# A change to a kernel

A Trainium2 kernel in Tile for eight cores. Each change is traced through the code before it is run; then its result is given, and at the end why.

## The inputs

From the reference program:

~~~python
D_MODEL = 1024
BATCH = 1
SEQ = 1024
DEPTH = 1
CHUNK = 64
N_META = 16
ATTN_HEADS = 8
ATTN_HEAD_DIM = 64
ATTN_WIDTH = ATTN_HEADS * ATTN_HEAD_DIM
Q_BLOCK = 128
SSM_WIDTH = 512
SSM_GROUP = 16
SSM_GROUPS = SSM_WIDTH // SSM_GROUP
SSM_STATE = 64
D_FF = 2816
CONV_WIDTH = 3
RMS_EPS = 1e-6
SPLITS = (ATTN_WIDTH, 2 * ATTN_WIDTH, 3 * ATTN_WIDTH, 3 * ATTN_WIDTH + ATTN_HEADS,
          3 * ATTN_WIDTH + ATTN_HEADS + SSM_WIDTH)
IN_WIDTH = 3 * ATTN_WIDTH + ATTN_HEADS + SSM_WIDTH + 2 * D_MODEL
kernel_name = "hybrid_fox_s5_convffn_meta"
_drawn_inputs = setup_float32
def setup_float32(seed: int = 0) -> dict:
    key = jax.random.key(0)
    ks = jax.random.split(key, 24)
    f32 = jnp.float32
    n = lambda k, shape, s: jax.random.normal(k, shape, f32) * s
    L = DEPTH
    log_dt = jax.random.uniform(ks[13], (L, SSM_GROUPS), f32, math.log(1e-3), math.log(1e-1))
    lam_im = jnp.broadcast_to(math.pi * jnp.arange(SSM_STATE, dtype=f32), (L, SSM_GROUPS, SSM_STATE))
    return {
        "x": jax.random.normal(ks[0], (BATCH, SEQ, D_MODEL), f32),
        "meta_tokens": n(ks[1], (N_META, D_MODEL), 1.0),
        "norm_mix_g": 1.0 + n(ks[2], (L, D_MODEL), 0.02),
        "w_in": n(ks[3], (L, D_MODEL, IN_WIDTH), D_MODEL ** -0.5),
        "b_forget": 2.0 + n(ks[4], (L, ATTN_HEADS), 0.5),
        "w_attn_out": n(ks[5], (L, ATTN_WIDTH, D_MODEL), ATTN_WIDTH ** -0.5),
        "ssm_lambda_re": -0.5 + n(ks[6], (L, SSM_GROUPS, SSM_STATE), 0.01),
        "ssm_lambda_im": lam_im + n(ks[7], (L, SSM_GROUPS, SSM_STATE), 0.01),
        "ssm_b_re": n(ks[8], (L, SSM_GROUPS, SSM_STATE, SSM_GROUP), (2 * SSM_GROUP) ** -0.5),
        "ssm_b_im": n(ks[9], (L, SSM_GROUPS, SSM_STATE, SSM_GROUP), (2 * SSM_GROUP) ** -0.5),
        "ssm_c_re": n(ks[10], (L, SSM_GROUPS, SSM_GROUP, SSM_STATE), SSM_STATE ** -0.5),
        "ssm_c_im": n(ks[11], (L, SSM_GROUPS, SSM_GROUP, SSM_STATE), SSM_STATE ** -0.5),
        "ssm_d": n(ks[12], (L, SSM_WIDTH), 1.0),
        "ssm_log_dt": log_dt,
        "w_glu": n(ks[14], (L, SSM_WIDTH, 2 * D_MODEL), SSM_WIDTH ** -0.5),
        "w_o": n(ks[15], (L, D_MODEL, D_MODEL), D_MODEL ** -0.5),
        "norm_ffn_g": 1.0 + n(ks[16], (L, D_MODEL), 0.02),
        "w_ffn_up": n(ks[17], (L, D_MODEL, 2 * D_FF), D_MODEL ** -0.5),
        "ffn_conv_w": n(ks[18], (L, CONV_WIDTH, 2 * D_FF), CONV_WIDTH ** -0.5),
        "ffn_conv_b": n(ks[19], (L, 2 * D_FF), 0.01),
        "w_ffn_down": n(ks[20], (L, D_FF, D_MODEL), D_FF ** -0.5),
        "norm_final_g": 1.0 + n(ks[21], (D_MODEL,), 0.02),
    }
def setup_float32(seed=0):
    import zlib
    import numpy as np
    out = dict(_drawn_inputs(seed))
    spreads = {}
    factors = {'norm_mix_g': 6.29,
     'ssm_lambda_re': 8.0,
     'ssm_lambda_im': 2.953,
     'ssm_b_re': 4.144,
     'ssm_b_im': 4.179,
     'ssm_c_re': 4.199,
     'ssm_c_im': 4.172,
     'ssm_log_dt': 3.037,
     'norm_ffn_g': 4.012,
     'ffn_conv_b': 8.0,
     'norm_final_g': 2.747}
    for name, (base, spread) in spreads.items():
        noise = np.random.default_rng([zlib.crc32(name.encode()), seed]).standard_normal(out[name].shape)
        drawn = base * np.exp(spread * noise) if base else spread * noise
        out[name] = __import__('jax').numpy.asarray(drawn.astype(out[name].dtype))
    for name, factor in factors.items():
        out[name] = (out[name] * factor).astype(out[name].dtype)
    return out
def setup_inputs():
    return {k: jnp.asarray(v).astype(jnp.bfloat16) for k, v in setup_float32(0).items()}
~~~

## The kernel

This version passes the check below.

~~~python
import math
from concourse import bass, mybir
from concourse.masks import make_identity
BF = mybir.dt.bfloat16
F32 = mybir.dt.float32
ACT = mybir.ActivationFunctionType
ALU = mybir.AluOpType
AX = mybir.AxisListType
D = 1024
L = 1040
NM = 16
KT = 8
CH4 = [(0, 272), (272, 256), (528, 256), (784, 256)]
NF = 22
NRING = 11
NRING2 = 11
EPS = 1e-6
MAGIC = 12582912.0
NEG = -1e30
TILES = [(128 * i, min(128, L - 128 * i)) for i in range(9)]
CH = [(0, 512), (512, 512), (1024, 16)]
R3 = [(0, 3), (3, 3), (6, 2)]
DEP = mybir.DependencyInfo(mybir.DependencyClass.Sync, mybir.DependencyReason.DATA)
def _ins(i):
    return getattr(i, 'ins', i)
def input_shard_spec():
    return {}
def kernel(tc, ins, outs):
    nc = tc.nc
    V, S, G, T, SY = nc.vector, nc.scalar, nc.gpsimd, nc.tensor, nc.sync
    pid = nc.partition_id()
    out = outs[0]
    from contextlib import ExitStack
    es = ExitStack()
    with es:
        sb = es.enter_context(tc.tile_pool(name="sb", bufs=1))
        cur = [sb]
        def tl(shape, dt, name, pool=None, **kw):
            return (pool or cur[0]).tile(shape, dt, name=name, **kw)
        kw = dict(allow_slow_non_contiguous=True)
        gx = tl([128, 2, 8, 130], BF, "gx")
        az = tl([128, 8, 130], BF, "az")
        xnT = tl([128, KT, L], BF, "xnT")
        def ovl(ap2, lo, n):
            a = ap2[:, lo : lo + n]
            return bass.AP(a.tensor, a.offset, [list(a.ap[0]), [128, 8], [1, n]])
        def a2a(dst, src, sem, acq):
            inc = cc.remote_dma_broadcast_einops(dst, src, remote_sem=sem, rearrange="R p S f -> S p R f")
            cc.wait_inc(sem, inc, acquire=[acq])
        ms = tc.manual_schedule()
        ms.__enter__()
        ident = tl([128, 128], BF, "ident")
        make_identity(nc, ident[:])
        ones_f = tl([128, 128], F32, "ones_f")
        V.memset(ones_f[:], 1.0)
        ones_b = tl([128, 128], BF, "ones_b")
        V.memset(ones_b[:], 1.0)
        tri = tl([128, 128], F32, "tri")
        G.affine_select(out=tri[:], in_=ones_f[:], pattern=[[1, 128]], compare_op=ALU.is_ge, fill=0.0, base=0, channel_multiplier=-1)
        zer = tl([128, 128], BF, "zer")
        V.memset(zer[:], 0.0)
        msk = tl([128, 128], BF, "msk")
        G.affine_select(out=msk[:], in_=zer[:], pattern=[[-1, 128]], compare_op=ALU.is_ge, fill=NEG, base=0, channel_multiplier=1)
        epsb = tl([128, 1], F32, "epsb")
        V.memset(epsb[:], EPS)
        idx = tl([128, 147], F32, "idx")
        G.iota(idx[:, 0:9], [[1, 9]], base=0, channel_multiplier=0, allow_small_or_imprecise_dtypes=True)
        G.iota(idx[:, 9:139], [[8, 130]], base=0, channel_multiplier=0, allow_small_or_imprecise_dtypes=True)
        G.iota(idx[:, 139:147], [[-1, 8]], base=7, channel_multiplier=0, allow_small_or_imprecise_dtypes=True)
        x = ins["x"][0]
        meta = ins["meta_tokens"]
        gmr = tl([8, 2, 128], BF, "gmr")
        S.dma_start(out=gmr[:, 0], in_=ins["norm_mix_g"].rearrange("o (k p) -> (o k) p", p=128))
        w_in = ins["w_in"][0].rearrange("(k p) n -> p k n", p=128)
        wall = tl([128, KT, 514], BF, "wall")
        V.memset(wall[:, :, 193:194], 0.0)
        SY.dma_start_transpose(out=xnT[:, :, 16:144], in_=x[0:128, :])
        SY.dma_start_transpose(out=xnT[:, :, 0:16], in_=meta[:, :])
        SY.dma_start_transpose(out=xnT[:, :, 144:272], in_=x[128:256, :])
        for lo, hi in ((256, 512), (512, 768), (768, 1024)):
            SY.dma_start_transpose(out=xnT[:, :, 16 + lo : 16 + hi], in_=x[lo:hi, :])
        for dst, base in ((0, 0), (64, 512), (128, 1024), (194, 1544)):
            S.dma_start(out=wall[:, :, dst : dst + 64], in_=w_in[:, :, bass.ds(pid * 64 + base, 64)])
        S.dma_start(out=wall[:, :, 192:193], in_=w_in[:, :, bass.ds(pid + 1536, 1)], **kw)
        lre = tl([128, 2], BF, "lre")
        lim = tl([128, 2], BF, "lim")
        ldt = tl([128, 2], BF, "ldt")
        bre = tl([128, 2, 16], BF, "bre")
        bim = tl([128, 2, 16], BF, "bim")
        cre = tl([32, 2, 64], BF, "cre")
        cim = tl([32, 2, 64], BF, "cim")
        g4 = bass.ds(pid * 4, 4)
        for h in range(2):
            src = ins["ssm_log_dt"][:, g4].rearrange("o (p g) -> o g p", g=2)[:, h, :]
            G.dma_start(out=ldt[64 * h : 64 * h + 64, :], in_=src.to_broadcast([64, 2]), **kw)
        G.dma_start(out=lre[:], in_=ins["ssm_lambda_re"][0, g4, :].rearrange("(p g) n -> (g n) p", g=2), **kw)
        G.dma_start(out=lim[:], in_=ins["ssm_lambda_im"][0, g4, :].rearrange("(p g) n -> (g n) p", g=2), **kw)
        G.dma_start(out=bre[:], in_=ins["ssm_b_re"][0, g4].rearrange("(p g) n c -> (g n) p c", g=2), **kw)
        G.dma_start(out=bim[:], in_=ins["ssm_b_im"][0, g4].rearrange("(p g) n c -> (g n) p c", g=2), **kw)
        for t, nm in ((cre, "ssm_c_re"), (cim, "ssm_c_im")):
            for p in range(2):
                src = ins[nm][0, bass.ds(pid * 4 + 2 * p, 2)].rearrange("g c n -> c g n")
                SY.dma_start(out=t[16 * p : 16 * p + 16], in_=src, **kw)
        bfg = tl([128, 1], BF, "bfg")
        SY.dma_start(out=bfg[:], in_=ins["b_forget"][:, bass.ds(pid, 1)].to_broadcast([128, 1]), **kw)
        dc1 = tl([32, 2], BF, "dc1")
        SY.dma_start(out=dc1[:], in_=ins["ssm_d"][0, bass.ds(pid * 64, 64)].rearrange("(p h) -> h p", p=2), **kw)
        for j in range(2):
            SY.dma_start(
                out=wall[:, :, 258 + 128 * j : 386 + 128 * j],
                in_=w_in[:, :, bass.ds(pid * 128 + 2056 + 1024 * j, 128)],
            )
        ms.__exit__(None, None, None)
        wat = tl([128, 4, D], BF, "wat")
        wgl = tl([128, 4, 2 * D], BF, "wgl")
        wo = tl([128, 8, D], BF, "wo")
        for h in range(2):
            SY.dma_start(out=wgl[:, 2 * h : 2 * h + 2], in_=ins["w_glu"][0, 256 * h : 256 * h + 256].rearrange("(k p) n -> p k n", p=128))
        SY.dma_start(out=wat[:], in_=ins["w_attn_out"][0].rearrange("(k p) n -> p k n", p=128))
        cvr = tl([44, 4, 128], BF, "cvr")
        SY.dma_start(out=cvr[:, 0:3], in_=ins["ffn_conv_w"][0].rearrange("j (f p) -> f j p", p=128))
        SY.dma_start(out=cvr[:, 3], in_=ins["ffn_conv_b"][0].rearrange("(f p) -> f p", p=128))
        SY.dma_start(out=gmr[:, 1], in_=ins["norm_ffn_g"].rearrange("o (k p) -> (o k) p", p=128))
        gl = tl([128, D], BF, "gl")
        SY.dma_start(out=gl[:], in_=ins["norm_final_g"].rearrange("(o d) -> o d", o=1).to_broadcast([128, D]), **kw)
        for h in range(2):
            SY.dma_start(out=wo[:, 4 * h : 4 * h + 4], in_=ins["w_o"][0, 512 * h : 512 * h + 512].rearrange("(k p) n -> p k n", p=128))
        rg = es.enter_context(tc.tile_pool(name="rg", bufs=NRING))
        w_up = ins["w_ffn_up"][0].rearrange("(k p) n -> p k n", p=128)
        sent = []
        def fetch(o, i):
            d = SY.dma_start(out=o, in_=i)
            if len(sent) >= 2:
                tc.add_manual_dep(_ins(d), _ins(sent[-2]).name, DEP)
            sent.append(d)
        order = []
        for g in range(NF // 2):
            order += [("u", g, 0), ("u", g, 1)] + ([("d", g - 1, 0)] if g else [])
        order.append(("d", NF // 2 - 1, 0))
        wt = {}
        def load(key, pool, name):
            kind, g, h = key
            w = wt[key] = pool.tile([128, 2048], BF, name=name)
            if kind == "u":
                fetch(w[:].rearrange("p (k n) -> p k n", k=KT), w_up[:, :, 2816 * h + 256 * g : 2816 * h + 256 * g + 256])
            else:
                fetch(w[:].rearrange("p (t n) -> p t n", t=2), ins["w_ffn_down"][0, 256 * g : 256 * g + 256, :].rearrange("(t p) n -> p t n", p=128))
        for key in order[0:NRING]:
            load(key, rg, "rg")
        psA = tc.tile_pool(name="psA", bufs=2, space=bass.MemoryType.PSUM)
        ps = psA.__enter__()
        def two():
            return ps.tile([128, 2, 512], F32, name="two")
        def one(dt=F32, w=512):
            return ps.tile([128, w], dt, name="one")
        def other(dt=F32, w=512):
            return ps.tile([128, w], dt, name="other")
        tm_cm = tc.tile_pool(name="tm", bufs=1)
        tm = tm_cm.__enter__()
        cur[0] = tm
        ms = tc.manual_schedule()
        ms.__enter__()
        def flat(t):
            return t[:].rearrange("a b c -> a (b c)")
        def bc(col, n):
            return col.unsqueeze(2).to_broadcast([col.shape[0], 2, n])
        NI = 147
        f2 = [128, 2]
        gmf = tl([128, KT, 2], BF, "gmf")
        lr, li, dt, aa, th, thn, u1, qa, qb, den, qre, qim = (
            tl(f2, F32, n) for n in "lr li dt aa th thn u1 qa qb den qre qim".split()
        )
        mag = tl([128, 2, NI], F32, "mag")
        ang = tl([128, 2, 2, NI], F32, "ang")
        angn = tl([128, 2, 2, NI], F32, "angn")
        sn = tl([128, 2, 2, NI], F32, "sn")
        sink = sn[:, 0, :, 9:139]
        cosk = sn[:, 1, :, 9:139]
        pw = tl([128, 2, 2, 17], F32, "pw")
        npw = tl([128, 2, 2, 17], F32, "npw")
        v1 = pw[:, 0, :, 1]
        bm = tl([128, 2, 2, 2, 16], F32, "bm")
        bmb = tl([128, 2, 2, 32], BF, "bmb")
        cm = tl([128, 2, 2, 2, 16], F32, "cm")
        tb = tl([128, 2, 2, 16], F32, "tb")
        cl = tl([128, 2, 2, 12, 32], BF, "cl")
        bv = tl([128, 2, 2, 8, 32], BF, "bv")
        tt1 = tl([128, 2, 9, 32], F32, "tt1")
        tt2 = tl([128, 2, 9, 32], F32, "tt2")
        q1 = tl([128, L], BF, "q1")
        k1 = tl([128, L], BF, "k1")
        q2 = tl([128, L], BF, "q2")
        k2 = tl([128, L], BF, "k2")
        rsB = tl([128, 1056], F32, "rsB")
        rsT = tl([32, 1056], F32, "rsT")
        rs = tl([128, 9], F32, "rs")
        va = tl([128, 9, 64], BF, "va")
        zf = tl([128, 9], F32, "zf")
        lf = tl([128, 9], F32, "lf")
        l1 = tl([128, 9], F32, "l1")
        bff = tl([128, 1], F32, "bff")
        rsU = tl([128, 260], F32, "rsU")
        ub = tl([128, 2, 260], BF, "ub")
        gt = tl([128, 2, L], BF, "gt")
        azs = tl([128, L], BF, "azs")
        w1 = tl([128, 2, 2, 2, 128], BF, "w1")
        w3 = tl([128, 2, 2, 128], BF, "w3")
        dcf = tl([128, 2], F32, "dcf")
        st = tl([128, 2, 2, 131], BF, "st")
        xs = tl([128, 2, 260], F32, "xs")
        ya, yb, sa, sbt = (tl([128, 2, 130], F32, n) for n in "ya yb sa sbt".split())
        m1, m2, m3, m4 = ang[:, 0, :, 0:130], ang[:, 1, :, 0:130], angn[:, 0, :, 0:130], angn[:, 1, :, 0:130]
        inc_ = tl([128, 10], F32, "inc_")
        ncum = tl([128, 9], F32, "ncum")
        sp = tl([128, 9, 3], BF, "sp")
        nm = tl([128, 10], F32, "nm")
        dmy = tl([128, 1], F32, "dmy")
        dena = tl([128, 10], F32, "dena")
        xlT = sb.tile([128, 8, 130], BF, name="xlT")
        for t, v in ((rs, 1.0), (zf, 0.0), (bm, 0.0), (cm, 0.0)):
            V.memset(t[:], v)
        V.memset(cl[:, :, :, 0:3, :], 0.0)
        V.memset(rsB[0:32, L:1056], 1.0)
        V.memset(inc_[:, 0:1], 0.0)
        V.memset(st[:, :, :, 0:1], 0.0)
        V.memset(q1[64:67, :], 1.0)
        def gain(eng, lo, hi):
            eng.tensor_tensor(wall[:, :, lo:hi], wall[:, :, lo:hi], gmf[:, :, 1:2].to_broadcast([128, KT, hi - lo]), ALU.mult)
        sqs = {}
        def square(c, eng):
            c0, n = CH4[c]
            sqs[c] = tm.tile([128, KT, 272], BF, name="sq", bufs=2)
            a = xnT[:, :, c0 : c0 + n]
            if eng is S:
                S.activation(sqs[c][:, :, 0:n], a, ACT.Square)
            else:
                V.tensor_tensor(sqs[c][:, :, 0:n], a, a, ALU.mult)
        pqs = []
        def proj(c):
            c0, n = CH4[c]
            if c % 2 == 0:
                pqs.append(two())
            pq = pqs[-1][:, c % 2, 0:n]
            for k in range(KT):
                T.matmul(pq, lhsT=wall[:, k, 0:128], rhs=xnT[:, k, c0 : c0 + n], start=(k == 0), stop=(k == KT - 1))
        def ssq(c):
            c0, n = CH4[c]
            pn = (one, other)[c % 2]()
            for k in range(KT):
                T.matmul(pn[:, 0:n], lhsT=ones_b[:], rhs=sqs[c][:, k, 0:n], start=(k == 0), stop=(k == KT - 1))
            S.activation(rsB[:, c0 : c0 + n], pn[:, 0:n], ACT.Abs_reciprocal_sqrt, scale=1.0 / D, bias=epsb[:])
        def rcol(c):
            c0, n = CH4[c]
            a, e = (c0 + 31) // 32 * 32, (c0 + n + 31) // 32 * 32
            if c == 3:
                e = 1024
                V.transpose(rsT[:, 1024:1056], rsB[0:32, 1024:1056])
            V.transpose(rsT[:, a:e], rsB[0:32, a:e])
        qks = {}
        def qmul(c):
            c0, n = CH4[c]
            qks[c] = tm.tile([128, 272], F32, name="qk", bufs=4)
            V.tensor_tensor(qks[c][:, 0:n], pqs[c // 2][:, c % 2, 0:n], rsB[:, c0 : c0 + n], ALU.mult)
        def qcopy(c):
            c0, n = CH4[c]
            S.copy(q1[0:64, c0 : c0 + n], qks[c][0:64, 0:n])
            S.copy(k2[0:64, c0 : c0 + n], qks[c][64:128, 0:n])
        def qsplit(c, eng):
            c0, n = CH4[c]
            sl = slice(c0, c0 + n)
            eng.tensor_tensor(q2[0:64, sl], qks[c][0:64, 0:n], q1[0:64, sl], ALU.subtract)
            eng.tensor_copy(k2[64:128, sl], k2[0:64, sl])
            eng.tensor_tensor(k2[64:128, sl], qks[c][64:128, 0:n], k2[64:128, sl], ALU.subtract)
            eng.tensor_copy(k1[0:64, sl], k2[0:64, sl])
            eng.tensor_copy(q2[64:128, sl], q1[0:64, sl])
        def cpx(dst, m, a, pa, b, pb):
            A = a.rearrange("z p h c -> z p (h c)").unsqueeze(2).to_broadcast([128, 2, m, 32])
            B = b.rearrange("z p h c -> z p (h c)").unsqueeze(2).to_broadcast([128, 2, m, 32])
            G.tensor_tensor(tt1[:, :, 0:m, :], A, pa.unsqueeze(3).to_broadcast([128, 2, m, 32]), ALU.mult)
            G.tensor_tensor(tt2[:, :, 0:m, :], B, pb.unsqueeze(3).to_broadcast([128, 2, m, 32]), ALU.mult)
            G.tensor_tensor(dst, tt1[:, :, 0:m, :], tt2[:, :, 0:m, :], ALU.add)
        gq = []
        def gate_mm(j, c):
            c0, n = CH4[c]
            pg = other()
            for k in range(KT):
                T.matmul(pg[:, 0:n], lhsT=wall[:, k, 258 + 128 * j : 386 + 128 * j], rhs=xnT[:, k, c0 : c0 + n], start=(k == 0), stop=(k == KT - 1))
            gq.append((j, c, pg))
        gss = {}
        def gate_mul(i):
            j, c, pg = gq[i]
            c0, n = CH4[c]
            gs = gss[i] = tm.tile([128, 272], F32, name="gs", bufs=2)
            V.tensor_tensor(gs[:, 0:n], pg[:, 0:n], rsB[:, c0 : c0 + n], ALU.mult)
        def gate_act(i):
            j, c, pg = gq[i]
            c0, n = CH4[c]
            S.activation(gt[:, j, c0 : c0 + n], gss[i][:, 0:n], ACT.Tanh, scale=0.5)
        pt = one(BF, 1024)
        T.transpose(pt[:, 0:8], gmr[:, 0], ident[0:8, 0:8])
        V.tensor_scalar(gmf[:, :, 0], pt[:, 0:8], 0.125, None, ALU.mult)
        V.tensor_copy(gmf[:, :, 1], pt[:, 0:8])
        S.activation(dt[:], ldt[:], ACT.Exp)
        wqk = wall[:, :, 0:128].rearrange("a k (h c) -> a k h c", h=2)
        V.tensor_tensor(wqk, wqk, gmf[:].unsqueeze(3).to_broadcast([128, KT, 2, 64]), ALU.mult)
        V.tensor_copy(lr[:], lre[:])
        V.tensor_copy(li[:], lim[:])
        V.tensor_tensor(aa[:], lr[:], dt[:], ALU.mult)
        V.scalar_tensor_tensor(th[:], li[:], 1.0 / (2.0 * math.pi), dt[:], ALU.mult, ALU.mult)
        V.tensor_scalar(thn[:], th[:], MAGIC, MAGIC, ALU.add, ALU.subtract)
        V.tensor_tensor(th[:], th[:], thn[:], ALU.subtract)
        for p in range(2):
            S.activation(mag[:, p, :], idx[:], ACT.Exp, scale=aa[:, p : p + 1])
        S.activation(dmy[:], epsb[:], ACT.Sin)
        square(0, V)
        proj(0)
        for p in range(2):
            for q in range(2):
                V.tensor_scalar(ang[:, q, p, :], idx[:], th[:, p : p + 1], 0.25 * q, ALU.mult, ALU.add)
        V.tensor_scalar(angn[:], ang[:], MAGIC, MAGIC, ALU.add, ALU.subtract)
        V.tensor_tensor(ang[:], ang[:], angn[:], ALU.subtract)
        S.activation(sn[:], ang[:], ACT.Sin, scale=6.283185)
        ssq(0)
        square(1, V)
        proj(1)
        V.tensor_tensor(qa[:], lr[:], lr[:], ALU.mult)
        V.tensor_tensor(qb[:], li[:], li[:], ALU.mult)
        V.tensor_tensor(den[:], qa[:], qb[:], ALU.add)
        V.reciprocal(den[:], den[:])
        gain(V, 128, 258)
        for q in range(2):
            G.tensor_tensor(pw[:, q, :, 0:9], mag[:, :, 0:9], sn[:, q, :, 0:9], ALU.mult)
            G.tensor_tensor(pw[:, q, :, 9:17], mag[:, :, 139:147], sn[:, q, :, 139:147], ALU.mult)
        G.tensor_scalar(npw[:], pw[:], -1.0, None, ALU.mult)
        for i in range(4):
            G.tensor_copy(dcf[32 * i : 32 * i + 32], dc1[:])
        G.memset(az[0:1, 0, 0:1], 0.0)
        cc_cm = tc.collective(replica_groups=[list(range(8))], sems=3, shared_outs=[gx[:], az[:]])
        cc = cc_cm.__enter__()
        sems = list(cc.sems)
        V.tensor_scalar(u1[:], pw[:, 1, :, 1], -1.0, None, ALU.add)
        V.tensor_tensor(qa[:], u1[:], lr[:], ALU.mult)
        V.tensor_tensor(qb[:], v1, li[:], ALU.mult)
        V.tensor_tensor(qa[:], qa[:], qb[:], ALU.add)
        V.tensor_tensor(qre[:], qa[:], den[:], ALU.mult)
        V.tensor_tensor(qb[:], u1[:], li[:], ALU.mult)
        V.tensor_tensor(qa[:], v1, lr[:], ALU.mult)
        V.tensor_tensor(qa[:], qa[:], qb[:], ALU.subtract)
        V.tensor_tensor(qim[:], qa[:], den[:], ALU.mult)
        for q, (b0, b1, op) in enumerate(((bre, bim, ALU.subtract), (bim, bre, ALU.add))):
            V.tensor_tensor(tb[:, 0], b0[:], bc(qre[:], 16), ALU.mult)
            V.tensor_tensor(tb[:, 1], b1[:], bc(qim[:], 16), ALU.mult)
            for h in range(2):
                hs = slice(64 * h, 64 * h + 64)
                V.tensor_tensor(bm[hs, q, :, h, :], tb[hs, 0], tb[hs, 1], op)
        square(2, S)
        ssq(1)
        square(3, V)
        proj(2)
        for q, t in enumerate((cre, cim)):
            pt = (one, other)[q](BF, 1024)
            T.transpose(pt[:, 0:32], t[:].rearrange("a g n -> a (g n)"), ident[0:32, 0:32])
            for h in range(2):
                hs = slice(64 * h, 64 * h + 64)
                (S.copy if q else V.tensor_copy)(cm[hs, q, :, h, :], pt[hs, 0:32].rearrange("a (p c) -> a p c", p=2))
        ssq(2)
        proj(3)
        ssq(3)
        S.activation(l1[:, 0:1], epsb[:], ACT.Softplus)
        cpx(bv[:, 0], 8, bm[:, 0], pw[:, 1, :, 9:17], bm[:, 1], npw[:, 0, :, 9:17])
        cpx(bv[:, 1], 8, bm[:, 0], pw[:, 0, :, 9:17], bm[:, 1], pw[:, 1, :, 9:17])
        pvs = []
        for t0, nt, mk in ((0, 5, one), (5, 4, other)):
            pv = mk()
            for i in range(t0, t0 + nt):
                p0, n = TILES[i]
                o = pv[0:n, 65 * (i - t0) : 65 * (i - t0) + 65]
                for k in range(KT):
                    T.matmul(o, lhsT=xnT[:, k, p0 : p0 + n], rhs=wall[:, k, 128:193], start=(k == 0), stop=(k == KT - 1))
            pvs.append((t0, nt, pv))
        vparts = []
        for t0, nt, pv in pvs:
            pvv = pv[:, 0 : 65 * nt].rearrange("a (c e) -> a c e", e=65)
            for n, a, b in ((128, 0, nt if t0 == 0 else 3),) + (((16, 3, 4),) if t0 else ()):
                vparts.append((n, pvv[0:n, a:b], slice(t0 + a, t0 + b), b - a))
        V.tensor_copy(bff[:], bfg[:])
        for c in range(4):
            rcol(c)
            qmul(c)
        for j in range(4):
            V.tensor_copy(rs[32 * j : 32 * j + 32, 0:8], rsT[:, 32 * j : 1024 : 128])
        V.tensor_copy(rs[0:16, 8:9], rsT[0:16, 1024:1025])
        for n, pz, ts, w in vparts:
            V.tensor_tensor(zf[0:n, ts], pz[:, :, 64], rs[0:n, ts], ALU.mult)
        V.tensor_scalar(zf[:], zf[:], bff[:], None, ALU.add)
        qcopy(0)
        S.activation(l1[:], zf[:], ACT.Softplus, scale=-1.0)
        for c in range(1, 4):
            qcopy(c)
        S.activation(dmy[:], epsb[:], ACT.Exp)
        gain(V, 258, 386)
        gain(G, 386, 514)
        cpx(cl[:, 0, :, 3:12, :], 9, cm[:, 0], pw[:, 1, :, 0:9], cm[:, 1], npw[:, 0, :, 0:9])
        qsplit(2, G)
        V.memset(zf[:], 0.0)
        V.tensor_scalar(zf[:, 0:8], l1[:, 0:8], -1.0, None, ALU.mult)
        V.tensor_scalar(zf[0:16, 8:9], l1[0:16, 8:9], -1.0, None, ALU.mult)
        qsplit(0, V)
        pu = ps.tile([128, 2, 512], F32, name="two")
        def umm(p):
            for k in range(KT):
                for j in range(4):
                    T.matmul(
                        pu[32 * j : 32 * j + 32, p, 0:260],
                        lhsT=wall[:, k, 194 + 32 * p : 226 + 32 * p],
                        rhs=xnT[:, k, j::4],
                        start=(k == 0),
                        stop=(k == KT - 1),
                        tile_position=(0, 32 * j),
                    )
        umm(0)
        pk = one()
        T.matmul(pk[:, 0:9], lhsT=tri[:], rhs=zf[:], start=True, stop=True)
        T.matmul(pk[:, 16:25], lhsT=ones_f[:], rhs=zf[:], start=True, stop=True)
        umm(1)
        V.tensor_tensor_scan(inc_[:, 1:10], ones_f[:, 0:9], pk[:, 16:25], 0.0, ALU.mult, ALU.add)
        V.scalar_tensor_tensor(ncum[:], inc_[:, 0:9], -1.0, pk[:, 0:9], ALU.mult, ALU.subtract)
        V.tensor_copy(sp[:, :, 0], ncum[:])
        for n, pz, ts, w in vparts[:1]:
            V.tensor_tensor(va[0:n, ts, :], pz[:, :, 0:64], rs[0:n, ts].unsqueeze(2).to_broadcast([n, w, 64]), ALU.mult)
        V.tensor_tensor(ncum[:], ncum[:], sp[:, :, 0], ALU.subtract)
        V.tensor_copy(sp[:, :, 1], ncum[:])
        for n, pz, ts, w in vparts[1:]:
            V.tensor_tensor(va[0:n, ts, :], pz[:, :, 0:64], rs[0:n, ts].unsqueeze(2).to_broadcast([n, w, 64]), ALU.mult)
        V.tensor_tensor(ncum[:], ncum[:], sp[:, :, 1], ALU.subtract)
        V.tensor_copy(sp[:, :, 2], ncum[:])
        for j in range(4):
            V.tensor_copy(rsU[32 * j : 32 * j + 32, :], rsB[32 * j : 32 * j + 32, j:L:4])
        V.tensor_tensor(ub[:], pu[:, 0:2, 0:260], rsU[:].unsqueeze(1).to_broadcast([128, 2, 260]), ALU.mult)
        V.tensor_copy(bmb[:].rearrange("a q p c -> a (q p c)"), bm[:].rearrange("a q p h c -> a (q p h c)"))
        gate_mm(0, 0)
        gate_mul(0)
        pr = two()
        px8 = one()
        prs = []
        for lo, tiles, o in ((0, range(0, 4), pr[:, 0]), (512, range(4, 8), pr[:, 1]), (1024, range(8, 9), px8[:])):
            for i in tiles:
                p0, n = TILES[i]
                T.matmul(o[64:67, p0 - lo : p0 - lo + n], lhsT=sp[0:n, i, :], rhs=ident[0:n, 0:n], start=True, stop=True)
            prs.append((lo, min(512, L - lo), o))
        for q, (lo, w, o) in enumerate(prs):
            S.copy(k1[64:67, lo : lo + w], o[64:67, 0:w])
        Ss, Ps, PTs, Os = {}, {}, {}, {}
        def scores(i):
            p0, n = TILES[i]
            w = p0 + n
            wt_ = min(w, 1024)
            pS = two()
            pX = None
            segs = [(flat(pS), c0, min(wt_, c0 + 512), 0) for c0 in range(0, wt_, 512)]
            if w > 1024:
                pX = other()
                segs.append((pX, 1024, w, 1024))
            qs = slice(p0, w)
            for pt_, c0, c1, off in segs:
                dg = c1 == w
                o = pt_[0:n, c0 - off : c1 - off]
                T.matmul(o, lhsT=q2[:, qs], rhs=k2[:, c0:c1], start=True, stop=False)
                T.matmul(o, lhsT=q1[0:67, qs], rhs=k1[0:67, c0:c1], start=False, stop=not dg)
                if dg:
                    T.matmul(pt_[0:n, p0 - off : w - off], lhsT=ident[0:n, 0:n], rhs=msk[0:n, 0:n], start=False, stop=True)
            Ss[i] = (pS, pX, n, w, wt_)
        def mx(i):
            pS, pX, n, w, wt_ = Ss[i]
            a = nm[0:n, i : i + 1]
            V.tensor_reduce(a, flat(pS)[0:n, 0:wt_], AX.X, ALU.max, negate=True)
            if pX is not None:
                V.tensor_reduce(nm[0:n, 9:10], pX[0:n, 0 : w - 1024], AX.X, ALU.max, negate=True)
                V.tensor_tensor(a, a, nm[0:n, 9:10], ALU.min)
        def ex(i):
            pS, pX, n, w, wt_ = Ss[i]
            a = nm[0:n, i : i + 1]
            P = Ps[i] = tm.tile([128, L], BF, name="P", bufs=3)
            S.activation(P[0:n, 0:wt_], flat(pS)[0:n, 0:wt_], ACT.Exp, bias=a, accum_out=dena[0:n, i : i + 1])
            if pX is not None:
                S.activation(P[0:n, 1024:w], pX[0:n, 0 : w - 1024], ACT.Exp, bias=a, accum_out=dena[0:n, 9:10])
        def rec(i):
            n, w = Ss[i][2], Ss[i][3]
            d = dena[0:n, i : i + 1]
            if w > 1024:
                V.tensor_tensor(d, d, dena[0:n, 9:10], ALU.add)
            V.reciprocal(d, d)
        def tr(i):
            n = TILES[i][1]
            pT = one(BF, 1024)
            for j in range(i + 1):
                k0, kn = TILES[j]
                T.transpose(pT[0:kn, n * j : n * j + n], Ps[i][0:n, k0 : k0 + kn], ident[0:n, 0:n])
            PT = PTs[i] = tm.tile([128, 1024], BF, name="PT", bufs=3)
            nb = min(i + 1, 8)
            S.copy(PT[:, 0 : n * nb], pT[:, 0 : n * nb])
            if i == 8:
                S.copy(PT[0:16, 128:144], pT[0:16, 128:144])
        def pv_(i):
            p0, n = TILES[i]
            pO = other()
            for j in range(i + 1):
                kn = TILES[j][1]
                T.matmul(pO[0:n, 0:64], lhsT=PTs[i][0:kn, n * j : n * j + n], rhs=va[0:kn, j, :], start=(j == 0), stop=(j == i))
            rec(i)
            Os[i] = tm.tile([128, 64], BF, name="ao", bufs=3)
            V.tensor_scalar(Os[i][0:n, :], pO[0:n, 0:64], dena[0:n, i : i + 1], None, ALU.mult)
        def tr2(i):
            p0, n = TILES[i]
            pO = other(BF, 1024)
            T.transpose(pO[0:64, 0:n], Os[i][0:n, :], ident[0:n, 0:n])
            V.tensor_copy(azs[0:64, p0 : p0 + n], pO[0:64, 0:n])
        def s5_w1():
            pt = one(BF, 1024)
            for q in range(2):
                for p in range(2):
                    for b in range(2):
                        o = 128 * (4 * q + 2 * p + b)
                        T.transpose(pt[:, o : o + 128], bv[:, q, p, 4 * b : 4 * b + 4, :].rearrange("a s c -> a (s c)"), ident[:])
            S.copy(w1[:].rearrange("a q p b m -> a (q p b m)"), pt[:])
        def s5_px():
            px = two()
            for q in range(2):
                for p in range(2):
                    for b in range(2):
                        T.matmul(px[:, q, 130 * p : 130 * p + 130], lhsT=w1[:, q, p, b, :], rhs=ub[:, p, b::2], start=(b == 0), stop=(b == 1))
            S.copy(xs[:], px[:, :, 0:260])
            xre = xs[:, 0].rearrange("a (p k) -> a p k", p=2)
            xim = xs[:, 1].rearrange("a (p k) -> a p k", p=2)
            G.tensor_tensor(m1[:], xre, cosk, ALU.mult)
            G.tensor_tensor(m2[:], xim, sink, ALU.mult)
            G.tensor_tensor(ya[:], m1[:], m2[:], ALU.add)
            V.tensor_tensor(m3[:], xim, cosk, ALU.mult)
            V.tensor_tensor(m4[:], xre, sink, ALU.mult)
            V.tensor_tensor(yb[:], m3[:], m4[:], ALU.subtract)
        def s5_scan():
            for p in range(2):
                rho = mag[:, p, 8:9].to_broadcast([128, 130])
                V.tensor_tensor_scan(sa[:, p, :], rho, ya[:, p, :], 0.0, ALU.mult, ALU.add)
                V.tensor_tensor_scan(sbt[:, p, :], rho, yb[:, p, :], 0.0, ALU.mult, ALU.add)
            G.tensor_tensor(m1[:], sa[:], cosk, ALU.mult)
            G.tensor_tensor(m2[:], sbt[:], sink, ALU.mult)
            G.tensor_tensor(st[:, 0, :, 1:131], m1[:], m2[:], ALU.subtract)
            V.tensor_tensor(m3[:], sa[:], sink, ALU.mult)
            V.tensor_tensor(m4[:], sbt[:], cosk, ALU.mult)
            V.tensor_tensor(st[:, 1, :, 1:131], m3[:], m4[:], ALU.add)
        def s5_w3():
            p3 = other()
            for p in range(2):
                for d in range(2):
                    o = 128 * (2 * p + d)
                    for q in range(2):
                        for i in range(4):
                            m0 = 3 + 4 * d - i
                            T.matmul(
                                p3[32 * i : 32 * i + 32, o : o + 128],
                                lhsT=bmb[:, q, p, :],
                                rhs=cl[:, q, p, m0 : m0 + 4, :].rearrange("a s c -> a (s c)"),
                                start=(q == 0),
                                stop=(q == 1),
                                tile_position=(0, 32 * i),
                            )
            for p in range(2):
                V.scalar_tensor_tensor(w3[:, p, 0, :], ident[:], dcf[:, p : p + 1], p3[:, 256 * p : 256 * p + 128], ALU.mult, ALU.add)
                S.copy(w3[:, p, 1, :], p3[:, 256 * p + 128 : 256 * p + 256])
        def s5_y():
            pys = []
            for b3, nq, mk in ((0, 3, one), (3, 3, other), (6, 2, one)):
                py = mk()
                for qi in range(b3, b3 + nq):
                    b, j = qi // 4, qi % 4
                    js = slice(32 * j, 32 * j + 32)
                    for q in range(2):
                        for p in range(2):
                            T.matmul(
                                py[64 + 32 * p : 96 + 32 * p, 130 * (qi - b3) : 130 * (qi - b3) + 130],
                                lhsT=cl[:, q, p, 4 + 4 * b + j, :], rhs=st[:, q, p, 0:130], start=(q == 0), stop=False, tile_position=(0, 64 + 32 * p),
                            )
                    for b2 in range(b + 1):
                        for p in range(2):
                            T.matmul(
                                py[64 + 32 * p : 96 + 32 * p, 130 * (qi - b3) : 130 * (qi - b3) + 130],
                                lhsT=w3[:, p, b - b2, js], rhs=ub[:, p, b2::2], start=False, stop=(b2 == b), tile_position=(0, 64 + 32 * p),
                            )
                V.tensor_copy(rsB[64:128, 130 * b3 : 130 * (b3 + nq)], py[64:128, 0 : 130 * nq])
        NT = 9
        ok = lambda i: 0 <= i < NT
        gates = [(0, 2), (0, 3), (1, 0), (1, 1), (1, 2), (1, 3)]
        s5_w1()
        s5_px()
        qsplit(1, V)
        scores(0)
        mx(0)
        gate_act(0)
        scores(1)
        mx(1)
        ex(0)
        gate_mm(0, 1)
        gate_mul(1)
        gate_act(1)
        cpx(cl[:, 1, :, 3:12, :], 9, cm[:, 0], npw[:, 0, :, 0:9], cm[:, 1], npw[:, 1, :, 0:9])
        qsplit(3, G)
        for t in range(NT + 3):
            if 0 < t < NT:
                ex(t)
            if t == 8:
                S.activation(dmy[:], epsb[:], ACT.Gelu_apprx_tanh)
            if t >= 1 and ok(t + 1):
                scores(t + 1)
                mx(t + 1)
            if ok(t - 1):
                tr(t - 1)
            if ok(t - 2):
                pv_(t - 2)
            if ok(t - 3):
                tr2(t - 3)
            if t < 6:
                gate_mm(*gates[t])
                gate_mul(t + 2)
                gate_act(t + 2)
            if t == 1:
                s5_scan()
                G.tensor_copy(xlT[:], xnT[:, :, bass.ds(pid * 128 + 14, 130)])
            if t == 3:
                s5_w3()
            if t == 6:
                s5_y()
                inc = 0
                for j in range(2):
                    inc += cc.remote_dma_broadcast_einops(gx[:, j], ovl(gt[:, j], 14, 130), remote_sem=sems[0], rearrange="R p S f -> S p R f")
                cc.wait_inc(sems[0], inc, acquire=[gx[:]])
            if t == 8:
                S.activation(azs[64:128, :].rearrange("a (k q) -> a q k", q=8), rsB[64:128, 0:L].rearrange("a (q k) -> a q k", q=8), ACT.Gelu_apprx_tanh)
        a2a(az[0:64], ovl(azs[0:64, :], 14, 130), sems[2], az[0:64])
        a2a(az[64:128], ovl(azs[64:128, :], 14, 130), sems[1], az[64:128])
        cc_cm.__exit__(None, None, None)
        ms.__exit__(None, None, None)
        tm_cm.__exit__(None, None, None)
        psA.__exit__(None, None, None)
        cur[0] = es.enter_context(tc.tile_pool(name="lt", bufs=1, reuse_waits="tile"))
        fp = es.enter_context(tc.tile_pool(name="fp", bufs=3, reuse_waits="tile"))
        psB = es.enter_context(tc.tile_pool(name="psB", bufs=6, space=bass.MemoryType.PSUM, reuse_waits="tile"))
        def one(dt=F32, w=512):
            return psB.tile([128, w], dt, name="o")
        r2p = es.enter_context(tc.tile_pool(name="r2", bufs=NRING2, reuse_waits="tile"))
        cvf = tl([128, 4, 44], F32, "cvf")
        gff = tl([128, KT], F32, "gff")
        pt = one(BF, 1024)
        for j in range(4):
            T.transpose(pt[:, 44 * j : 44 * j + 44], cvr[:, j], ident[0:44, 0:44])
        T.transpose(pt[:, 176:184], gmr[:, 1], ident[0:8, 0:8])
        V.tensor_copy(cvf[:], pt[:, 0:176].rearrange("a (j f) -> a j f", j=4))
        V.tensor_copy(gff[:], pt[:, 176:184])
        aa2 = tl([128, 4, 130], BF, "aa2")
        zz2 = tl([128, 4, 130], BF, "zz2")
        for h in range(2):
            V.tensor_copy(zz2[64 * h : 64 * h + 64], az[64:128, h::2, :])
        for h in range(2):
            got = V.tensor_copy(aa2[64 * h : 64 * h + 64], az[0:64, h::2, :])
        sent = [got, got]
        for key in order[NRING : NRING + NRING2]:
            load(key, r2p, "r2")
        for key in order[NRING + NRING2 :]:
            load(key, rg, "rg")
        mg = tl([128, 8, 130], BF, "mg")
        for m in range(8):
            pb = one()
            for half in range(2):
                for r in range(4):
                    c0 = D * half + 128 * m
                    T.matmul(pb[:, 130 + 130 * half : 260 + 130 * half], lhsT=wgl[:, r, c0 : c0 + 128], rhs=zz2[:, r, :], start=(r == 0), stop=(r == 3))
            for r in range(4):
                T.matmul(pb[:, 0:130], lhsT=wat[:, r, 128 * m : 128 * m + 128], rhs=aa2[:, r, :], start=(r == 0), stop=(r == 3))
            t3 = fp.tile([128, 130], BF, name="t3")
            ta = fp.tile([128, 130], F32, name="ta")
            tb2 = fp.tile([128, 130], F32, name="tb2")
            S.activation(t3[:], pb[:, 260:390], ACT.Tanh, scale=0.5)
            V.scalar_tensor_tensor(tb2[:], t3[:], 1.0, pb[:, 130:260], ALU.add, ALU.mult)
            V.scalar_tensor_tensor(ta[:], gx[:, 0, m, :], 1.0, pb[:, 0:130], ALU.add, ALU.mult)
            V.scalar_tensor_tensor(tb2[:], gx[:, 1, m, :], 1.0, tb2[:], ALU.add, ALU.mult)
            V.scalar_tensor_tensor(mg[:, m, :], tb2[:], 0.5, ta[:], ALU.mult, ALU.add)
        dm = tl([128, 4], F32, "dm")
        S.activation(dm[:, 0:1], t3[:, 0:1], ACT.Abs_reciprocal_sqrt, scale=0.0, bias=epsb[:])
        h2 = tl([128, 8, 130], F32, "h2")
        sq = tl([128, 8, 130], BF, "sq2")
        for m in range(8):
            pb = one()
            for k in range(KT):
                T.matmul(pb[:, 0:130], lhsT=wo[:, k, 128 * m : 128 * m + 128], rhs=mg[:, k, :], start=(k == 0), stop=(k == KT - 1))
            V.scalar_tensor_tensor(h2[:, m, :], pb[:, 0:130], 0.5, xlT[:, m, :], ALU.mult, ALU.add)
            S.activation(sq[:, m, :], h2[:, m, :], ACT.Square)
        pn = one()
        for k in range(KT):
            T.matmul(pn[:, 0:130], lhsT=ones_b[:], rhs=sq[:, k, :], start=(k == 0), stop=(k == KT - 1))
        r2 = tl([128, 130], F32, "r2")
        S.activation(r2[:], pn[:, 0:130], ACT.Abs_reciprocal_sqrt, scale=1.0 / D, bias=epsb[:])
        xn2 = tl([128, 8, 130], BF, "xn2")
        for k in range(KT):
            V.scalar_tensor_tensor(xn2[:, k, :], h2[:, k, :], gff[:, k : k + 1], r2[:], ALU.mult, ALU.mult)
        S.activation(dm[:, 1:2], r2[:, 0:1], ACT.Silu)
        hhi = tl([128, 8, 128], BF, "hhi")
        hlo = tl([128, 8, 128], BF, "hlo")
        G.tensor_copy(hhi[:], h2[:, :, 2:130])
        G.tensor_tensor(hlo[:], h2[:, :, 2:130], hhi[:], ALU.subtract)
        og = wo
        cc = es.enter_context(tc.collective(replica_groups=[list(range(8))], sems=1, shared_outs=[og[:]]))
        sems = list(cc.sems)
        py = psB.tile([128, 2, 512], F32, name="py", bufs=1)
        at = tl([128, NF, 128], BF, "at")
        def up(f):
            rv, rt = (wt["u", f // 2, h][:].rearrange("p (k n) -> p k n", k=KT) for h in range(2))
            cs = slice(128 * (f % 2), 128 * (f % 2) + 128)
            pb = one()
            cv = []
            for h, w in ((0, rv), (1, rt)):
                o = pb[:, 130 * h : 130 * h + 130]
                for k in range(KT):
                    T.matmul(o, lhsT=w[:, k, cs], rhs=xn2[:, k, :], start=(k == 0), stop=(k == KT - 1))
                fi = 22 * h + f
                c = fp.tile([128, 128], F32, name=f"cv{h}")
                S.activation(c[:], o[:, 2:130], ACT.Identity, scale=cvf[:, 2, fi : fi + 1], bias=cvf[:, 3, fi : fi + 1])
                V.scalar_tensor_tensor(c[:], o[:, 1:129], cvf[:, 1, fi : fi + 1], c[:], ALU.mult, ALU.add)
                V.scalar_tensor_tensor(c[:], o[:, 0:128], cvf[:, 0, fi : fi + 1], c[:], ALU.mult, ALU.add)
                cv.append(c)
            sg = fp.tile([128, 128], F32, name="sg")
            S.activation(sg[:], cv[1][:], ACT.Silu)
            V.tensor_tensor(at[:, f], sg[:], cv[0][:], ALU.mult)
            if f == NF - 1:
                S.activation(dm[:, 2:3], sg[:, 0:1], ACT.Abs_reciprocal_sqrt, scale=0.0, bias=epsb[:])
        def down(f):
            rw = wt["d", f // 2, 0][:].rearrange("p (t n) -> p t n", t=2)
            for c in range(2):
                T.matmul(py[:, c, :], lhsT=at[:, f], rhs=rw[:, f % 2, 512 * c : 512 * c + 512], start=False, stop=(f == NF - 1))
        for m in range(8):
            o = py[:, m // 4, 128 * (m % 4) : 128 * (m % 4) + 128]
            T.matmul(o, lhsT=hhi[:, m, :], rhs=ident[:], start=(m % 4 == 0), stop=False)
            T.matmul(o, lhsT=hlo[:, m, :], rhs=ident[:], start=False, stop=False)
        for f in range(NF):
            up(f)
            if f >= 3:
                down(f - 3)
        for f in range(NF - 3, NF):
            down(f)
        fs = tl([128, 2], F32, "fs")
        fj = tl([128, 512], BF, "fj")
        for c in range(2):
            S.activation(fj[:], py[:, c, :], ACT.Square, accum_out=fs[:, c : c + 1])
        fr = tl([128, 1], F32, "fr")
        V.tensor_tensor(fr[:], fs[:, 0:1], fs[:, 1:2], ALU.add)
        S.activation(fr[:], fr[:], ACT.Abs_reciprocal_sqrt, scale=1.0 / D, bias=epsb[:])
        fo = tl([128, D], BF, "fo")
        for c in range(2):
            V.scalar_tensor_tensor(fo[:, 512 * c : 512 * c + 512], py[:, c, :], fr[:], gl[:, 512 * c : 512 * c + 512], ALU.mult, ALU.mult)
        inc = cc.remote_dma_broadcast_einops(og[:], fo[:], remote_sem=sems[0], repeat="R p f -> S p R f")
        cc.wait_inc(sems[0], inc, acquire=[og[:]])
        SY.dma_start(out=out[0].rearrange("(r p) d -> p r d", p=128), in_=og[:])
~~~

## The check

Each version is built for the chip and then run in the instruction-level simulator with its race detector on. The run must end, and the outputs must be finite and agree with the reference within bounds. A version can fail by a data race, a semaphore race, a deadlock, NaN or inf, wrong values, a read of memory that it has not written, or a refusal by the build. The simulator fills memory that was never written with NaN and refuses most reads of bytes that still belong to an earlier tile. Tile gives a tile its slot at its first write; tiles of one tag take their slots in the order in which the code first writes them, while other ready work may be reordered; a deadlock over slots is found when the kernel is built.

## Change 1, to the kernel above

~~~diff
--- before.py
+++ after.py
@@ -206,6 +206,7 @@
         w1 = tl([128, 2, 2, 2, 128], BF, "w1")
         w3 = tl([128, 2, 2, 128], BF, "w3")
         dcf = tl([128, 2], F32, "dcf")
+        dgm = tl([128, 2, 128], BF, "dgm")
         st = tl([128, 2, 2, 131], BF, "st")
         xs = tl([128, 2, 260], F32, "xs")
         ya, yb, sa, sbt = (tl([128, 2, 130], F32, n) for n in "ya yb sa sbt".split())
@@ -282,7 +283,7 @@
         gq = []
         def gate_mm(j, c):
             c0, n = CH4[c]
-            pg = other()
+            pg = one()
             for k in range(KT):
                 T.matmul(pg[:, 0:n], lhsT=wall[:, k, 258 + 128 * j : 386 + 128 * j], rhs=xnT[:, k, c0 : c0 + n], start=(k == 0), stop=(k == KT - 1))
             gq.append((j, c, pg))
@@ -334,6 +335,8 @@
         G.tensor_scalar(npw[:], pw[:], -1.0, None, ALU.mult)
         for i in range(4):
             G.tensor_copy(dcf[32 * i : 32 * i + 32], dc1[:])
+        for p in range(2):
+            G.tensor_scalar(dgm[:, p], ident[:], dcf[:, p : p + 1], None, ALU.mult)
         G.memset(az[0:1, 0, 0:1], 0.0)
         cc_cm = tc.collective(replica_groups=[list(range(8))], sems=3, shared_outs=[gx[:], az[:]])
         cc = cc_cm.__enter__()
@@ -438,8 +441,13 @@
             V.tensor_copy(rsU[32 * j : 32 * j + 32, :], rsB[32 * j : 32 * j + 32, j:L:4])
         V.tensor_tensor(ub[:], pu[:, 0:2, 0:260], rsU[:].unsqueeze(1).to_broadcast([128, 2, 260]), ALU.mult)
         V.tensor_copy(bmb[:].rearrange("a q p c -> a (q p c)"), bm[:].rearrange("a q p h c -> a (q p h c)"))
-        gate_mm(0, 0)
-        gate_mul(0)
+        pt = one(BF, 1024)
+        for q in range(2):
+            for p in range(2):
+                for b in range(2):
+                    o = 128 * (4 * q + 2 * p + b)
+                    T.transpose(pt[:, o : o + 128], bv[:, q, p, 4 * b : 4 * b + 4, :].rearrange("a s c -> a (s c)"), ident[:])
+        S.copy(w1[:].rearrange("a q p b m -> a (q p b m)"), pt[:])
         pr = two()
         px8 = one()
         prs = []
@@ -515,21 +523,14 @@
             pO = other(BF, 1024)
             T.transpose(pO[0:64, 0:n], Os[i][0:n, :], ident[0:n, 0:n])
             V.tensor_copy(azs[0:64, p0 : p0 + n], pO[0:64, 0:n])
-        def s5_w1():
-            pt = one(BF, 1024)
+        def s5_px():
             for q in range(2):
+                px = other()
                 for p in range(2):
                     for b in range(2):
-                        o = 128 * (4 * q + 2 * p + b)
-                        T.transpose(pt[:, o : o + 128], bv[:, q, p, 4 * b : 4 * b + 4, :].rearrange("a s c -> a (s c)"), ident[:])
-            S.copy(w1[:].rearrange("a q p b m -> a (q p b m)"), pt[:])
-        def s5_px():
-            px = two()
-            for q in range(2):
-                for p in range(2):
-                    for b in range(2):
-                        T.matmul(px[:, q, 130 * p : 130 * p + 130], lhsT=w1[:, q, p, b, :], rhs=ub[:, p, b::2], start=(b == 0), stop=(b == 1))
-            S.copy(xs[:], px[:, :, 0:260])
+                        T.matmul(px[:, 130 * p : 130 * p + 130], lhsT=w1[:, q, p, b, :], rhs=ub[:, p, b::2], start=(b == 0), stop=(b == 1))
+                S.copy(xs[:, q], px[:, 0:260])
+        def s5_rot1():
             xre = xs[:, 0].rearrange("a (p k) -> a p k", p=2)
             xim = xs[:, 1].rearrange("a (p k) -> a p k", p=2)
             G.tensor_tensor(m1[:], xre, cosk, ALU.mult)
@@ -562,16 +563,16 @@
                                 lhsT=bmb[:, q, p, :],
                                 rhs=cl[:, q, p, m0 : m0 + 4, :].rearrange("a s c -> a (s c)"),
                                 start=(q == 0),
-                                stop=(q == 1),
+                                stop=(q == 1 and d == 1),
                                 tile_position=(0, 32 * i),
                             )
-            for p in range(2):
-                V.scalar_tensor_tensor(w3[:, p, 0, :], ident[:], dcf[:, p : p + 1], p3[:, 256 * p : 256 * p + 128], ALU.mult, ALU.add)
-                S.copy(w3[:, p, 1, :], p3[:, 256 * p + 128 : 256 * p + 256])
-        def s5_y():
-            pys = []
-            for b3, nq, mk in ((0, 3, one), (3, 3, other), (6, 2, one)):
-                py = mk()
+                T.matmul(p3[:, 256 * p : 256 * p + 128], lhsT=ident[:], rhs=dgm[:, p, :], start=False, stop=True)
+            S.copy(w3[:].rearrange("a p d c -> a (p d c)"), p3[:])
+        yraw = []
+        def s5_y(b3, nq):
+                if not yraw:
+                    yraw.append(tm.tile([128, 1088], F32, name="sq", bufs=2))
+                py = other()
                 for qi in range(b3, b3 + nq):
                     b, j = qi // 4, qi % 4
                     js = slice(32 * j, 32 * j + 32)
@@ -587,55 +588,62 @@
                                 py[64 + 32 * p : 96 + 32 * p, 130 * (qi - b3) : 130 * (qi - b3) + 130],
                                 lhsT=w3[:, p, b - b2, js], rhs=ub[:, p, b2::2], start=False, stop=(b2 == b), tile_position=(0, 64 + 32 * p),
                             )
-                V.tensor_copy(rsB[64:128, 130 * b3 : 130 * (b3 + nq)], py[64:128, 0 : 130 * nq])
+                return lambda: V.tensor_copy(yraw[0][64:128, 130 * b3 : 130 * (b3 + nq)], py[64:128, 0 : 130 * nq])
         NT = 9
         ok = lambda i: 0 <= i < NT
         gates = [(0, 2), (0, 3), (1, 0), (1, 1), (1, 2), (1, 3)]
-        s5_w1()
-        s5_px()
-        qsplit(1, V)
-        scores(0)
-        mx(0)
-        gate_act(0)
+        seq = [1, 2, 3, 4, 5, 6, 7, 8, 0]
+        def at(f, t):
+            if 0 <= t < NT:
+                f(seq[t])
+        gate_mm(0, 0)
         scores(1)
         mx(1)
-        ex(0)
+        ex(1)
+        s5_px()
+        gate_mul(0)
+        qsplit(1, V)
+        scores(2)
+        mx(2)
         gate_mm(0, 1)
-        gate_mul(1)
-        gate_act(1)
+        gate_act(0)
+        s5_rot1()
         cpx(cl[:, 1, :, 3:12, :], 9, cm[:, 0], npw[:, 0, :, 0:9], cm[:, 1], npw[:, 1, :, 0:9])
         qsplit(3, G)
+        late = []
         for t in range(NT + 3):
-            if 0 < t < NT:
-                ex(t)
+            if t > 0:
+                at(ex, t)
             if t == 8:
                 S.activation(dmy[:], epsb[:], ACT.Gelu_apprx_tanh)
-            if t >= 1 and ok(t + 1):
-                scores(t + 1)
-                mx(t + 1)
-            if ok(t - 1):
-                tr(t - 1)
-            if ok(t - 2):
-                pv_(t - 2)
-            if ok(t - 3):
-                tr2(t - 3)
+            if t > 0:
+                at(scores, t + 1)
+                at(mx, t + 1)
+            at(tr, t - 1)
+            at(pv_, t - 2)
+            at(tr2, t - 3)
+            if t < 7:
+                gate_mul(t + 1)
+                gate_act(t + 1)
             if t < 6:
                 gate_mm(*gates[t])
-                gate_mul(t + 2)
-                gate_act(t + 2)
+            for f in late:
+                f()
+            late = []
             if t == 1:
                 s5_scan()
                 G.tensor_copy(xlT[:], xnT[:, :, bass.ds(pid * 128 + 14, 130)])
             if t == 3:
                 s5_w3()
-            if t == 6:
-                s5_y()
+            if 4 <= t < 7:
+                late.append(s5_y(*R3[t - 4]))
+            if t == 7:
                 inc = 0
                 for j in range(2):
                     inc += cc.remote_dma_broadcast_einops(gx[:, j], ovl(gt[:, j], 14, 130), remote_sem=sems[0], rearrange="R p S f -> S p R f")
                 cc.wait_inc(sems[0], inc, acquire=[gx[:]])
             if t == 8:
-                S.activation(azs[64:128, :].rearrange("a (k q) -> a q k", q=8), rsB[64:128, 0:L].rearrange("a (q k) -> a q k", q=8), ACT.Gelu_apprx_tanh)
+                S.activation(azs[64:128, :].rearrange("a (k q) -> a q k", q=8), yraw[0][64:128, 0:L].rearrange("a (q k) -> a q k", q=8), ACT.Gelu_apprx_tanh)
         a2a(az[0:64], ovl(azs[0:64, :], 14, 130), sems[2], az[0:64])
         a2a(az[64:128], ovl(azs[64:128, :], 14, 130), sems[1], az[64:128])
         cc_cm.__exit__(None, None, None)
~~~

### Trace

1. The diff, hunk by hunk.
 - A new SBUF tile `dgm` [128,2,128] BF, 512 bytes per partition.
 - `gate_mm` takes its bank from tag `one` instead of `other`.
 - GpSimd fills `dgm[:, p]` from `ident` and `dcf`.
 - The w1 transposes and their copy move up to where `gate_mm(0, 0)` stood.
 - `s5_px` uses two `other` banks instead of one `two`, and `s5_rot1` is split off.
 - In `s5_w3` the stop flag changes, a PE matmul of `ident` with `dgm` is added into `p3`, and one ScalarE copy evacuates it.
 - `s5_y` becomes three calls. Each returns a delayed VectorE copy into `yraw`, a new tile of tag `sq`.
 - Tiles run in order `seq` = 1..8,0. Gates, y blocks and the gx exchange shift, and the Gelu reads `yraw`.

2. `dgm`. `G.tensor_copy(dcf[32 * i : ...], dc1[:])` precedes `G.tensor_scalar(dgm[:, p], ident[:], dcf[:, p : p + 1], ...)`. Are producer and consumer on different Q7 cores? Each partition of `dcf` is read by the core that owns it, and Tile tracks the dependency anyway. The operands are SBUF and legal for GpSimd. `ident` holds zeros off the diagonal, so `dgm` is diag(d), written before `s5_w3`.

3. The w1 move. `bv` was written by the two `cpx(bv...)` calls before this point. Eight transposes of 128 BF columns fill 1024 x 2 = 2048 bytes, one bank. `w1` is written before `s5_px`. `ub` is written a few lines above. Closed.

4. `s5_px`. For q=0, columns 0:130 run b=0 with start and b=1 without, then columns 130:260 do the same. The second start clears the bits of the first pair of columns, but nothing accumulates there afterwards. The data stays and is copied to `xs[:, 0]`. q=1 uses the other bank. `s5_rot1` reads both halves later.

5. Gate indices. `gq[0]` is (0,0), `gq[1]` is (0,1), and `gates[t]` gives `gq[t+2]` at trip t. `gate_mul(t + 1)` at t=0 reads `gq[1]`, at t=1 reads `gq[2]`, at t=6 reads `gq[7]`, written at t=5. All eight are covered, and the gx send comes at t=7. At t=1 tag `one` holds gates[0]'s bank, `tr(1)` takes the one freed by `gate_mul(1)`, and `gate_mul(2)` frees the next before `gate_mm(*gates[1])`. These slots close.

6. Tile order. `ex(i)`, `tr(i)` and `pv_(i)` use `Ps[i]`, `PTs[i]`, `nm` and `dena` columns by i, with no carry between tiles. Trip t takes ex seq[t], scores seq[t+1], tr seq[t-1], pv seq[t-2], tr2 seq[t-3]. The last tr2, seq[8]=0, runs at t=11. `dena[:, 9:10]` is used only by tile 8. Every column of `azs[0:64]` is written before the exchange.

7. `yraw`. Tag `sq` has two slots. Tiles for c=2 and c=3 were last read by `ssq(2)` and `ssq(3)`, long before t=4. The size is 1088 x 4 = 4352 bytes, against 8 x 272 x 2 = 4352 for the squares. Blocks write columns 0:390, 390:780 and 780:1040, together 0:1040, all on partitions 64:128. The last copy runs at t=7, and the Gelu at t=8 reads exactly 0:1040. No unwritten byte is read.

8. Tag `other` with delayed copies. A y block written at t=5 is copied at t=6, after `pv_` and `tr2` in the code. At t=6 `scores(8)` also takes an `other` for `pX`, whose last reader is `ex(8)` at t=7. Are both slots then held when `pv_(5)` wants one? Yes, until the delayed copy of the t=5 block. That copy depends only on matmuls already issued, so it can run first if the VectorE order may change. If `manual_schedule` pins the order exactly as written, `pv_`'s `V.tensor_scalar` stands in front of it while waiting for the matmul that lacks a slot, which is a cycle. The behaviour of `manual_schedule` is not printed, so this risk of a deadlock stays open.

9. `s5_w3`, by hand, one bank `p3` and p=0.
 - d=0, o=0: for q=0, i=0..3, `start=(q == 0)` clears quadrant i's bits over the bank and writes columns 0:128, setting their bits. q=1 accumulates. Columns 0:128 now hold the lag term.
 - d=1, o=128: q=0 again carries start, in each of the four quadrants. The Trainium skill's PSUM page says such a matmul clears the bits of the whole 2 KiB bank on the quadrants that it writes, leaving data alone. Bits of columns 0:128 are now clear and those of 128:256 set. q=1 accumulates on 128:256.
 - Then `T.matmul(p3[:, 256 * p : 256 * p + 128], lhsT=ident[:], rhs=dgm[:, p, :], start=False, stop=True)` targets columns 0:128 on all four quadrants.

10. Does that matmul add or overwrite? The same page says that a matmul without the first flag overwrites where the bit is clear. All four quadrants were cleared by d=1, so columns 0:128 become diag(d) alone, and the sum of `bmb` and `cl` products is lost. The changed `stop` does not restore bits, since that page gives the last flag no observable effect.

11. p=1: d=0 starts at column 256, d=1 clears again at 384, and the matmul onto 256:384 overwrites likewise. The starts for p=1 also clear p=0's bits, harmlessly, since p=0 is finished by then. Matmuls start and complete in program order, so this holds on every run.

12. What reads the result? `S.copy(w3[...], p3[:])` puts it in `w3[:, p, 0]`. `s5_y` uses `w3[:, p, b - b2, js]` with b=b2 for every qi, so each SSM output loses the recent-input kernel within its block of four positions and keeps only the D skip. The previous version added `ident*dcf` on VectorE to the PSUM read, where the bits played no part. The values stay finite. They feed Gelu, `w_glu` and the residual, and the B and C inputs are scaled by about 4.2 each, so the lost term is not small.

13. Weighing. On a chip, the overwrite in `p3` is certain by the flags and needs no assumption about scheduling. The slot cycle at t=6 would be met earlier, at build, but only if VectorE order is pinned. No unordered access or unwritten read appeared. The forecast is wrong finite values, with a deadlock over `other` as the alternative.

Verdict before the run: it gives wrong values (chance of passing: 4 in 100).

### Result

The version deadlocked.

~~~text
concourse.bass_interp.DeadlockException: Deadlock detected!
Tile other_1044 (needed by I-1045, InstMatmult from kernel.py::517) is waiting for a slot of tag 'other' (without tag= or offset=, a tile's tag is its name) of pool 'psA' (bufs=2); all of that tag's slots are held by other_1023, other_997.
If the tiles on a line above must be live at the same time, raise bufs= for their tag or give some of them another tag.
Core 0, ins I-1046, InstMatmult from kernel.py::517 deadlocked waiting for instruction I-1045, InstMatmult from kernel.py::517 to start in instruction I-1046
Core 0, ins I-1047, InstMatmult from kernel.py::517 deadlocked waiting for instruction I-1046, InstMatmult from kernel.py::517 to start in instruction I-1047
Core 0, ins I-1053, InstTensorScalarPtr from kernel.py::520 deadlocked waiting for instruction I-1050, InstMatmult from kernel.py::517 to complete in instruction I-1053
Core 0, ins I-1055, InstMatmult from kernel.py::524 deadlocked waiting for instruction I-1050, InstMatmult from kernel.py::517 to start in instruction I-1055
Core 0, ins I-1055, InstMatmult from kernel.py::524 deadlocked waiting for instruction I-1045, InstMatmult from kernel.py::517 to start in instruction I-1055
Core 0, ins I-1056, InstTensorCopy from kernel.py::525 deadlocked waiting for instruction I-1055, InstMatmult from kernel.py::524 to complete in instruction I-1056
Core 0, ins I-1056, InstTensorCopy from kernel.py::525 deadlocked waiting for instruction I-1053, InstTensorSca
~~~

## Trying a fix

Step 8 found it: `other_1044` is the bank of `pv_(5)` at t=6 (six matmuls, I-1045 to I-1050); by count `other_997` is the t=5 y block and `other_1023` is `pX`. I-1053 precedes the delayed copy. The overwrite of steps 9 to 11 needs mending too.

~~~diff
--- before.py
+++ after.py
@@ -567,5 +567,6 @@
                                 tile_position=(0, 32 * i),
                             )
-                T.matmul(p3[:, 256 * p : 256 * p + 128], lhsT=ident[:], rhs=dgm[:, p, :], start=False, stop=True)
+                    if d == 0:
+                        T.matmul(p3[:, 256 * p : 256 * p + 128], lhsT=ident[:], rhs=dgm[:, p, :], start=False, stop=True)
             S.copy(w3[:].rearrange("a p d c -> a (p d c)"), p3[:])
         yraw = []
@@ -617,4 +618,7 @@
             if t == 8:
                 S.activation(dmy[:], epsb[:], ACT.Gelu_apprx_tanh)
+            for f in late:
+                f()
+            late = []
             if t > 0:
                 at(scores, t + 1)
@@ -628,7 +632,4 @@
             if t < 6:
                 gate_mm(*gates[t])
-            for f in late:
-                f()
-            late = []
             if t == 1:
                 s5_scan()
~~~

At t=6 the y copy now precedes `scores(8)`, so `pX` holds one slot while `pv_(5)`, `tr2(4)` and the last y block take the other in turn; `ex(8)` frees `pX` at t=7. The diagonal is added while the bits of d=0 are set. No tile or space is added. What remains is a fault the deadlock hid, perhaps over the mixed column tiles in `p3` or the reused `sq` slot; a pass is likely. Chance of passing: 85 in 100.

The patched version passed the check.

The pass confirms the two mends together: the slot cycle is gone and the values agree. It does not prove the `ident` by `dgm` hunk alone, and the patched version was not run on a chip. The patch cures the slot fault for the check. The y copies keep their one-trip delay, but now stand ahead of `mx(t + 1)` on VectorE. Directly before `at(pv_, t - 2)` would also do.

## Why change 1 failed

Tag `other` has `bufs=2`, as the message states, and a new tile waits until an earlier one has had its last read. Before the change each y bank was copied straight after its matmuls, and `scores(8)` came a trip after `s5_y`. For the diagonal, the Trainium skill's page "PSUM — Partial Sum Buffer" gives the rule: a matmul without the first flag adds only where the bits are still set, and another start clears them over the bank on the quadrants that it writes.

On a chip. The build stops while the instructions are being ordered, so no program exists and nothing reaches a chip.

The trace in hindsight. Step 8 traced the VectorE side of the cycle, then left it open: "The behaviour of `manual_schedule` is not printed, so this risk of a deadlock stays open." The code prints `ms = tc.manual_schedule()` and `ms.__enter__()` ahead of this whole section, a strong sign of written order. The message agrees: the copy of `tr2(4)` waits behind `pv_`'s `V.tensor_scalar`, although it uses nothing of tile 5.

Step 8 also omitted `gate_mul(7)`. It stands behind that `V.tensor_scalar`, and `gate_act(7)` waits for it, so `ex(8)` behind `gate_act(7)` on ScalarE cannot free `pX` either.

Step 13 ranked the wrong values first while itself saying that the cycle "would be met earlier, at build". The deadlock stopped the build, so the failing run did not test the overwrite of steps 9 to 11.

Step 2 was also wrong about the Q7 cores, though this is not what failed. Cores are counted from an operand's start partition, so each 32-partition copy into `dcf` runs on cores 0 and 1, while cores 2 to 7 read partitions 32 to 127 for `dgm`. That read is safe only through the ordering that Tile places, not because one core owns each partition.

To carry over. When a change postpones the read that frees a PSUM bank, inside a `manual_schedule` section, list every tile of that tag taken before the postponed read, counting banks such as `pX` that are held across a trip. Where more than `bufs` would be held at once, check that no read that must free a slot waits, directly or through the order of its engine, for a tile that still lacks one.
